# A change to a kernel

A Trainium2 kernel in raw Bass. Each change is traced through the code before it is run; then its result is given, and at the end why.

## The inputs

From the reference program:

~~~python
D_MODEL = 1024
BATCH = 1
SEQ = 256
DEPTH = 2
DEC_BATCH = 8
DEC_SEQ = 8
PAST_LEN = 1024
PAGE_SIZE = 128
N_MIXERS = 2
N_GDN_LAYERS = (DEPTH + 1) // 2
N_NSA_LAYERS = DEPTH // 2
RMS_EPS = 1e-6
GDN_QK_HEADS = 8
GDN_V_HEADS = 16
GDN_DK = 128
GDN_DV = 128
GDN_QK_DIM = GDN_QK_HEADS * GDN_DK
GDN_V_DIM = GDN_V_HEADS * GDN_DV
GDN_CONV_CH = 2 * GDN_QK_DIM + GDN_V_DIM
GDN_CONV_W = 4
GDN_CHUNK = 64
GDN_PROJ = GDN_CONV_CH + GDN_V_DIM + 2 * GDN_V_HEADS
NSA_HEADS = 16
NSA_KV_GROUPS = 4
NSA_GROUP_SIZE = NSA_HEADS // NSA_KV_GROUPS
NSA_DH = 64
NSA_Q_DIM = NSA_HEADS * NSA_DH
NSA_KV_DIM = NSA_KV_GROUPS * NSA_DH
NSA_N_KV = 6
NSA_N_GATES = 3
NSA_PROJ = NSA_Q_DIM + NSA_N_KV * NSA_KV_DIM + NSA_N_GATES * NSA_HEADS
CMP_STRIDE = 16
CMP_LEN = 2 * CMP_STRIDE
CMP_HIDDEN = 256
SEL_BLOCK = 64
SEL_TOPN = 8
WINDOW = 512
NSA_Q_BLOCK = 64
NEG_INF = -1e30
FORCE_SCORE = 1e9
D_FF = 2816
FFN_CONV_W = 3
kernel_name = "hybrid_gdn_nsa_convffn_step"
~~~

The reference program's inputs, by name, type and shape:

~~~text
x_prompt: float32 [1, 256, 1024]
x_sample: float32 [8, 8, 1024]
cache_nsa_kv: float32 [1, 80, 128, 4, 4, 64]
cache_nsa_win: float32 [1, 8, 512, 2, 4, 64]
state_gdn_s: float32 [1, 8, 16, 128, 128]
state_gdn_conv: float32 [1, 8, 3, 4096]
state_ffn_conv: float32 [2, 8, 2, 2816]
page_table: int32 [8, 8]
gdn_norm: float32 [1, 1024]
gdn_w_in: float32 [1, 1024, 6176]
gdn_conv_w: float32 [1, 4, 4096]
gdn_a_log: float32 [1, 16]
gdn_dt_bias: float32 [1, 16]
gdn_out_norm: float32 [1, 128]
gdn_w_out: float32 [1, 2048, 1024]
nsa_norm: float32 [1, 1024]
nsa_w_in: float32 [1, 1024, 2608]
nsa_cmp_pe: float32 [1, 2, 32, 64]
nsa_cmp_w1: float32 [1, 2, 32, 64, 256]
nsa_cmp_w2: float32 [1, 2, 256, 64]
nsa_w_out: float32 [1, 1024, 1024]
ffn_norm: float32 [2, 1024]
ffn_w_up: float32 [2, 1024, 5632]
ffn_conv_w: float32 [2, 3, 2816]
ffn_w_down: float32 [2, 2816, 1024]
final_norm: float32 [1024]
~~~

## The kernel

This version passes the check below. Parts that the changes do not touch are left out, as marked.

~~~python
from contextlib import ExitStack
import numpy as np
import concourse.bass as bass
from concourse import mybir
ALU = mybir.AluOpType
ACT = mybir.ActivationFunctionType
F32 = mybir.dt.float32
F32R = mybir.dt.float32r
I32 = mybir.dt.int32
AX = mybir.AxisListType
P = 128
D = 1024
KD = D // P
TP, NB, TQ = 256, 8, 8
TS = NB * TQ
T = TP + TS
# ... lines 17 to 23 left out
FF = 2816
# ... lines 25 to 27 left out
HEADS, GROUPS, DH = 16, 4, 64
REP = HEADS // GROUPS
Q_DIM = HEADS * DH
# ... lines 31 to 39 left out
PCMP = PSUB - 1
# ... lines 41 to 45 left out
RING = 4
# ... lines 47 to 135 left out
        self.sem, self.order, self.at, self.first = sem, order, 0, len(order) if lag else 1 if loop else 0
        self.index = {name: n for n, name in enumerate(order)}
        assert len(self.index) == len(order)
    def step(self, name):
        assert self.order[self.at] == name, (name, self.order[self.at])
        self.at = (self.at + 1) % len(self.order)
        return 1
    def count(self, name, it=0):
        return it * len(self.order) + self.index[name] + 1 + self.first
    def all_before(self, it, extra=0):
        return it * len(self.order) + extra + self.first
# ... lines 147 to 164 left out
def build(nc, ins, outs, where, base_cols):
    ctx = ExitStack()
    with ctx:
        def sem(name):
            return ctx.enter_context(nc.semaphore(name))
        def steps(name, order, loop=False, lag=False):
            return Steps(sem(name), order, loop, lag)
# ... lines 172 to 176 left out
        psum = ctx.enter_context(nc.psum_tensor("psum", [P, 8, 512], F32))
# ... lines 178 to 248 left out
        for tb, rows in ((0, P), (1, P), (2, TS)):
# ... lines 250 to 268 left out
        S1 = dict(pe=steps("turned", [f"g{n}" for n in range(7)] + ["sum"] + [f"g{n}" for n in range(7, NTURN)]),
                  dve=steps("turned_copied_dve", ["g0", "g2", "half0", "quarter0", "tile0", "g4", "half1", "quarter1", "tile1",
                                                  "half2", "quarter2", "tile2", "g6", "inverse"] + [f"scaled{k}" for k in range(KD)]),
                  act=steps("turned_copied_act", ["g1", "square0", "g3", "square1", "g5", "square2", "root", "g7", "g8", "g9", "g10", "g11"]))
# ... lines 273 to 287 left out
            pe.matmul(psum[:, SUM_BANK, 0:T], ones, rinv, start=True, stop=True).then_inc(pe_steps.sem, pe_steps.step("sum"))
# ... lines 289 to 370 left out
                self.pe_steps = steps(f"{name}_summed", ["sum"])
# ... lines 372 to 398 left out
                pe.matmul(psum[:, SUM_BANK, 0:T], ones, rinv, start=True, stop=True).then_inc(self.pe_steps.sem, self.pe_steps.step("sum"))
            def act_root(self, act):
                act.wait_ge(self.pe_steps.sem, self.pe_steps.count("sum"))
# ... lines 402 to 437 left out
        def stream(sp, name, source, only=None):
# ... lines 439 to 494 left out
        def multiply_unit(pe, name, i, j, tile, high, low, kn, lanes=(0, 1), from_tile=None):
            w = UNITS[name][0] + j
            pe.wait_ge(lo_done, w + 4 * i + 1)
            lo, hi = ring_lo[w % RING], (hi_wide if "down" in name else hi_ring)[w % RING]
# ... lines 499 to 562 left out
        def pe_gdn_in(pe):
# ... lines 564 to 579 left out
            for half in range(2):
                for k in range(KD):
                    cols = slice(half * VH, (half + 1) * VH)
# ... lines 583 to 681 left out
        def dve_gates(dve):
# ... lines 683 to 722 left out
            turned = psum[:, 5, 0:3 * 4 * VH].rearrange("p (u c h) -> p u c h", u=3, c=4)
# ... lines 724 to 753 left out
        W3 = 3 * P
        kS = space.take(W3)
        qS = space.take(T)
        hd = []
# ... lines 758 to 765 left out
        ktok = space.take(3, P)
# ... lines 767 to 771 left out
        row_src = [hd[h]["rows"][32 * h:32 * h + VH] for h in range(2)]
        row_ones = [ones[32 * h:32 * h + VH, :] for h in range(2)]
        o_heads = qkv[:, 2 * QKH:, :]
        SMALL, LEVELS = 5, 7
        head_size = 320 + 3 * W3 + 3 * T + W3 + 2 * P + NB * P + 6 * P
        pair_of = lambda at, n: space.take(2, head_size, off=scratch + W3 + T)[:, :, at:at + n].rearrange("p h (c q j) -> p h c q j", q=4, j=32)
        at_blocks, bts_blocks = pair_of(T + W3, W3), pair_of(T + 2 * W3, W3)
        compact = [const("spare")[:, 192 * x:192 * (x + 1)] for x in range(4)]
# ... lines 780 to 786 stand in the diff
            dve=steps("core_dve", both(["bts", "d", "cd", "at1"]) + ["atc", "ya", "yb", "x0"] + both(["at2"])
# ... lines 788 to 795 stand in the diff
        w1 = space.take(2, 16, CHID, off=at)
# ... lines 797 to 800 left out
        TURNED = 2
        turned = [space.take(4 * P, off=at + x * 4 * P) for x in range(TURNED)]
        turned_low = [rounded(f"turned_low{x}", turned[x]) for x in range(TURNED)]
        at += TURNED * 4 * P
        turned_high = [rounded(f"turned_high{x}", space.take(4 * P, off=o)) for x, o in ((0, at), (1, where["spare"][0] + 768))]
# ... lines 806 to 818 left out
        cmp_out = [sem("compressed_keys_stored"), sem("compressed_values_stored")]
# ... lines 820 to 827 stand in the diff
# ... lines 828 to 830 left out
            def load_raw(g, v, x, taken=None):
                for n in range(2 * NPG):
                    page = sp.value_load(pages_sb[0:1, bass.ds(2 * NPG * g + NB * NPG * v + n, 1)], min_val=0, max_val=NPOOL - 1)
                    if n == 0 and taken is not None:
                        sp.wait_ge(C["pe"].sem, taken)
                    src = kv_sub[bass.ds(page, 1)].rearrange("o n s c -> (o n) s c")[:, 8 * x:8 * x + 8, v * KV_DIM:(v + 1) * KV_DIM]
                    sp.dma_start(raw[x][8 * n:8 * n + 8], src).then_inc(raw_in[x], 16)
            def store_pair(g, v):
                i = g + 4 * v
                for h in range(2):
# ... lines 841 to 847 stand in the diff
                    sp.dma_start(cv_dram[:, bass.ds(2 * g, 2), :], cv_stage).then_inc(cmp_out[1], 16)
            def next_raw(g, v, x, i):
                load_raw(g, v, x, taken=C["pe"].count(f"t{4 * x + 3}", i))
            def load_w1_values(m):
                sp.wait_ge(C["pe"].sem, C["pe"].count(f"u{m}", 3))
                rows = ins["nsa_cmp_w1"][0, 1].rearrange("s d h -> (s d) h").rearrange("(a c p) h -> c p a h", p=P, a=2)
                sp.dma_start(w1[:, 0].rearrange("p (a c) h -> p c a h", a=2)[:, m], rows[m]).then_inc(w1_values_in[m], 16)
            new = outs["gdn_s_sample"].rearrange("l b h k v -> (l h) k b v")
            first = outs["gdn_s_prompt"].rearrange("l b h k v -> (l b h) k v")
            for x in range(2):
                load_raw(0, 0, x)
            for v in range(2):
# ... lines 860 to 867 left out
# ... lines 868 to 874 stand in the diff
# ... lines 875 to 881 left out
        def pe_bias_columns(pe):
            pe.wait_ge(bias_act, 1)
            for t in range(2):
# ... lines 885 to 921 stand in the diff
                        for e in range(2):
                            g = 2 * x + e
                            last = pe.matmul(psum[64 * e:64 * e + DH, T_BANK, x * NC2:(x + 1) * NC2], w2_cmp[:, t, :],
                                             cmp_hid[t][:, group_at(g):group_at(g) + NC2], start=(t == 0), stop=(t == 1))
            else:
                for g in range(GROUPS):
                    for t in range(2):
                        for b in range(2):
# ... lines 930 to 1005 stand in the diff
                    pe.wait_ge(dve_steps.sem, dve_steps.count(ready, i))
                    pe.matmul(psum[0:32, bank, 4 * P - 8:4 * P], compact[1 if name == "cp" else 3][:, 0:32], ident[:, 0:8], start=True, stop=True)
                    for h, c in blocks_of:
                        for q in range(4):
# ... lines 1010 to 1021 stand in the diff
                    pe.wait_ge(dve_steps.sem, dve_steps.count(f"Y{h}" if k == SMALL else f"x{k - 1}{h}", i))
# ... lines 1023 to 1029 stand in the diff
                        pe.wait_ge(dve_steps.sem, dve_steps.count(f"p{k}{h}", i))
                        for c0, n in chunk[:2]:
                            last = pe.matmul(psum[:, A_BANK[h], c0:c0 + n], d["Y"][:, c0:c0 + P], d["P"][:, c0:c0 + n], start=True, stop=True)
                        last.then_inc(pe_steps.sem, pe_steps.step(f"x{k}{h}"))
                for h in range(2):
# ... lines 1035 to 1038 left out
                    for c0, n in chunk[:2]:
# ... lines 1040 to 1047 stand in the diff
                for u in range(3):
                    last = pe.transpose(psum[:, A_BANK[h], u * P:(u + 1) * P], hd[h]["v"][:, u * P:(u + 1) * P], ident)
# ... lines 1050 to 1056 stand in the diff
                for b in range(4):
                    for x in range(2):
                        for e in range(2):
                            last = pe.matmul(psum[64 * x + 32 * e:64 * x + 32 * e + 32, B_BANK[h], 3 * P:4 * P], kqmask[:, e, b, x, :],
                                             hd[h]["S0"][:, 4 * e + b, :], start=(b == 0), stop=(b == 3))
                last.then_inc(pe_steps.sem, pe_steps.step(f"ks{h}"))
            for h in range(2):
                d = hd[h]
                pe.wait_ge(dve_steps.sem, dve_steps.count(f"rs{h}", i))
                pe.wait_ge(act_steps.sem, act_steps.count(f"r{h}", i))
# ... lines 1067 to 1073 stand in the diff
                pe.wait_ge(act_steps.sem, act_steps.count(f"qs{h}", i))
                pe.matmul(psum[:, B_BANK[h], 0:P], d["kdec"][:, 0, :], d["vn"][:, 0, :], start=True, stop=True).then_inc(pe_steps.sem, pe_steps.step(f"s1{h}"))
            turn_rows(pe, i, 7)
            for h in range(2):
# ... lines 1078 to 1089 stand in the diff
                pe.matmul(psum[:, B_BANK[h], 3 * P:4 * P], d["kdec"][:, 1, :], d["vn"][:, 1, :], start=True, stop=True).then_inc(pe_steps.sem, pe_steps.step(f"s2{h}"))
            for h in range(2):
                d, o = hd[h], psum[:, A_BANK[h], :]
                pe.matmul(o[:, 0:P], d["vn"][:, 0, :], d["qkd"][:, 0:P], start=True, stop=True)
                pe.matmul(o[:, P:TP], d["vn"][:, 1, :], d["qkd"][:, P:TP], start=True, stop=False)
# ... lines 1095 to 1101 stand in the diff
                pe.wait_ge(act_steps.sem, act_steps.count(f"o{h}", i))
                pe.wait_ge(dve_steps.sem, dve_steps.count(f"s2{h}", i))
                for x, b in ((0, A_BANK[h]), (1, B_BANK[h])):
# ... lines 1105 to 1114 stand in the diff
            act.wait_ge(bias_pe, 1)
            act.copy(bias_rows, psum[:, 6, 0:CHID]).then_inc(bias_act, 1)
            act.wait_ge(bias_pe, 2)
            act.copy(pe_bias, psum[:, 4, 0:4]).then_inc(bias_act, 1)
# ... lines 1119 to 1155 stand in the diff
                for u in range(3):
                    r = P if u < 2 else TS
                    last = act.activation(hd[h]["R"][0:r, u, :], psum[0:r, A_BANK[h], u * P:(u + 1) * P], ACT.Copy,
                                          scale=gtok[0:r, u, C_B, bass.ds(2 * i + h, 1)])
                last.then_inc(act_steps.sem, act_steps.step(f"r{h}"))
            for h in range(2):
# ... lines 1162 to 1169 stand in the diff
            act.wait_ge(S5["pool"].sem, S5["pool"].count("kmask", i))
            for x in ("k", "q"):
# ... lines 1172 to 1178 stand in the diff
            dve_steps, pe_steps, act_steps, pool_steps = S5["dve"], S5["pe"], S5["act"], S5["pool"]
            dve.sem_inc(dve_steps.sem, dve_steps.first - 4)
            for h in range(2):
                rows_of(dve, 0, h).then_inc(dve_steps.sem, 2)
            dve.memset(kS[:, T:W3], 0.0).then_inc(pads, 1)
            for h in hd:
                for name in ("v", "at", "bts", "Y"):
                    dve.memset(h[name][:, T:W3], 0.0).then_inc(pads, 1)
# ... lines 1187 to 1190 left out
            with dve.Fori(0, QKH) as i:
                for h in range(2):
                    dve.wait_ge(pe_steps.sem, pe_steps.count(f"rows{h}", i))
                    dve.tensor_tensor(hd[h]["bts"][:, 0:T], psum[:, B_BANK[h], 0:T], const("strict3"), ALU.mult).then_inc(dve_steps.sem, dve_steps.step(f"bts{h}"))
# ... lines 1195 to 1197 left out
                        last = dve.tensor_scalar(hd[h]["dec"][:, c0:c0 + n], psum[:, A_BANK[h], c0:c0 + n], col(P, u, C_G, i, h), 0.0,
                                                 ALU.subtract, ALU.min)
# ... lines 1200 to 1202 left out
                    dve.tensor_tensor(hd[h]["dec"], hd[h]["dec"], const("causal3"), ALU.mult).then_inc(dve_steps.sem, dve_steps.step(f"cd{h}"))
# ... lines 1204 to 1206 left out
                        dve.wait_ge(pe_steps.sem, pe_steps.count("gram", i))
# ... lines 1208 to 1258 left out
                        dve.tensor_tensor(pair(hd[h]["P"][:, 0:n]), pair(psum[:, A_BANK[h], 0:n]),
                                          const(f"level{k}").unsqueeze(1).to_broadcast([P, 2, P]), ALU.mult).then_inc(dve_steps.sem, dve_steps.step(f"p{k}{h}"))
# ... lines 1261 to 1279 left out
                for h in range(2):
                    dve.wait_ge(pe_steps.sem, pe_steps.count(f"ks1{h}", i))
                    dve.scalar_tensor_tensor(out=hd[h]["R"][:, 1, :], in0=psum[:, B_BANK[h], P:2 * P], scalar=col(P, 1, C_N, i, h),
                                                    in1=hd[h]["R"][:, 1, :], op0=ALU.mult, op1=ALU.add).then_inc(dve_steps.sem, dve_steps.step(f"r1{h}"))
                for h in range(2):
                    dve.wait_ge(pe_steps.sem, pe_steps.count(f"v1{h}", i))
                    dve.tensor_copy(hd[h]["vn"][:, 1, :], psum[:, B_BANK[h], 2 * P:3 * P]).then_inc(dve_steps.sem, dve_steps.step(f"vn1{h}"))
                for h in range(2):
# ... lines 1288 to 1290 left out
                    dve.scalar_tensor_tensor(out=hd[h]["S"][:, 1, :], in0=hd[h]["S"][:, 0, :], scalar=hd[h]["egc"][:, TP - 1:TP],
                                                    in1=psum[:, B_BANK[h], 3 * P:4 * P], op0=ALU.mult, op1=ALU.add).then_inc(dve_steps.sem, dve_steps.step(f"s2{h}"))
# ... lines 1293 to 1295 left out
                for h in range(2):
                    dve.wait_ge(pe_steps.sem, pe_steps.count(f"snew{h}", i))
                    dve.wait_ge(pool_steps.sem, pool_steps.count(f"s0g{h}", i))
# ... lines 1299 to 1310 stand in the diff
        def split_w1(pool, v, m):
            part = lambda ap: ap.rearrange("p (a c) h -> p c a h", a=2)[:, m]
            if v:
                pool.wait_ge(w1_values_in[m], 16)
# ... lines 1315 to 1331 stand in the diff
                last = pool.tensor_tensor(kqmask[:, :, :, x, :], four.unsqueeze(1).to_broadcast([P, 2, 4, 32]),
                                          src[:, TP:T].rearrange("p (e c) -> p e c", e=2).unsqueeze(2).to_broadcast([P, 2, 4, 32]), ALU.mult)
            last.then_inc(pool_steps.sem, pool_steps.step("kmask"))
            pool.wait_ge(state_out, STATES * i + 16)
# ... lines 1336 to 1351 stand in the diff
        SPREAD_BANKS = (4, 5, 6, 7)
        S6 = dict(pe=steps("gate_norm_pe", [f"sum{g}" for g in range(8)] + [f"wide{j}" for j in range(VH)]),
                  act=steps("gate_norm_act", [f"sq{g}" for g in range(8)] + ["root"]),
# ... lines 1355 to 1357 left out
        def act_gate_norm(act):
            for g in range(8):
                if g >= 2:
                    act.wait_ge(S6["pe"].sem, S6["pe"].count(f"sum{g - 2}"))
# ... lines 1362 to 1416 left out
        def ffn_stage(l, norm, next_norm):
# ... lines 1418 to 1426 left out
            rows = space.take(FF, parts=18, off=dead)
# ... lines 1428 to 1446 left out
            def pe(eng):
                def unit(i, j, from_tile=None):
                    multiply_unit(eng, up, i, j, tile, h_high, lambda k: low_rounded[:, k, :], KD, from_tile=from_tile)
                def turn_tail(i, j, done):
# ... lines 1451 to 1453 left out
                    ins_ = eng.transpose(psum[0:nt, 4, j * P:(j + 1) * P], tails[:, j, 0:nt], ident)
# ... lines 1455 to 1568 left out
        def nsa_stages():
# ... lines 1570 to 1607 left out
            def stream_in(sp):
                w0 = UNITS["nsa_in"][0]
                w = ins["nsa_w_in"][0].rearrange("(k p) n -> p k n", p=P)
                for n in range(10):
                    sp.wait_ge(unit_done, w0 + n - RING + 1)
                    sl = slot(w0 + n)[:, 0:KD * 256]
                    if n < 4:
                        c0 = (n // 2) * 512 + (n % 2) * P
                        views = [(sl.rearrange("p (k r h d) -> p k r h d", k=KD, r=2, h=2)[:, :, r, h, :],
                                  w[:, :, c0 + 256 * h + DH * r:c0 + 256 * h + DH * (r + 1)]) for h in range(2) for r in range(2)]
                    else:
                        c0 = Q_DIM + (n - 4) * 256
# ... lines 1620 to 1875 left out
            X_BANK, T_BANK_K, Y_BANK, Z_BANK, P_BANK = (0, 1, 2), 3, 4, 5, (6, 7)
# ... lines 1877 to 2370 left out
            def copy(eng, kind):
                for n in range(6):
                    if n % 2 == (kind == "dve"):
                        dst, src = y[:, n // 2, 512 * (n % 2):512 * (n % 2) + 512], psum[:, Y_BANK[n], :]
                        scale = inv_rows[:, n // 2:n // 2 + 1]
                        ins_ = eng.tensor_scalar(dst, src, scale, None, ALU.mult) if kind == "dve" else eng.activation(dst, src, ACT.Copy, scale=scale)
                        ins_.then_inc(s[kind].sem, s[kind].step(f"g{n}"))
# ... lines 2378 to 2594 left out
def kernel(**inputs):
# ... lines 2596 to 2607 left out
    outs = {name: nc.dram_tensor(f"out_{name}_dram", shape, _mybir.dt.float32, kind="ExternalOutput").ap()
# ... lines 2609 to 2612 left out
~~~

## The check

Each version is built for the chip and then run in the instruction-level simulator with its race detector on. The run must end, and the outputs must be finite and agree with the reference within bounds. A version can fail by a data race, a semaphore race, a deadlock, NaN or inf, wrong values, a read of memory that it has not written, or a refusal by the build. The simulator fills memory that was never written with NaN and refuses most reads of bytes that still belong to an earlier tile. The race detector takes semaphore waits and drains, with what follows from them, as order. Queue order serves between TensorE's matmuls and transposes, except in the row-tile case below; on another engine it does not order a compute instruction's write after an earlier compute instruction's read, whatever the distance. It also counts as data races, when nothing orders them, two engines on one PSUM bank and 32-partition quadrant, reads included; two matmuls from different row tiles of one tiling mode into one bank and quadrant; and two Pool instructions in which different Q7 cores both read or both write the same 16 partitions, the cores being counted from each operand's start partition. A wait on an engine's compute instruction covers its earlier compute instructions. Most reads of SBUF or PSUM bytes last written under another tensor's name are refused, padding included.

## Change 1, to the kernel above

~~~diff
--- before.py
+++ after.py
@@ -780,7 +780,7 @@
         at_c, X_c, Y_c, P_c = (x.rearrange("p (h c j) -> p h c j", h=2, c=3) for x in compact)
         both = lambda names: [f"{x}{h}" for x in names for h in range(2)]
         S5 = dict(
-            pe=steps("core_pe", ["gram0", "ktok", "gram"] + both(["rows"])
+            pe=steps("core_pe", ["gram0", "gram"] + both(["rows"]) + ["ktok"]
                      + [f"{x}{k}" for k in range(1, SMALL) for x in ("cp", "cx")]
                      + [f"{x}{k}{h}" for k in range(SMALL, LEVELS) for x in "pxy" for h in range(2) if not (x == "x" and k == LEVELS - 1)]
                      + both(["vtok", "ks", "v0", "s1", "ks1", "v1", "s2", "o"]) + both(["snew"]), lag=True),
@@ -788,8 +788,8 @@
                       + ["cp1"] + both(["qkd"]) + ["cx1", "cy1"] + both(["qd"]) + [f"{x}{k}" for k in range(2, SMALL) for x in ("cp", "cx", "cy")]
                       + both(["X", "Y"]) + [f"{x}{k}{h}" for k in range(SMALL, LEVELS) for x in "pxy" for h in range(2) if not (x == "x" and k == LEVELS - 1)]
                       + both(["rs", "vn0", "vns", "s1", "r1", "vn1", "s2", "row"]) + both(["snew"]), lag=True),
-            act=steps("core_act", both(["v"]) + ["ktok"] + both(["egc", "dec", "kdec", "r"]) + both(["qs"]) + both(["o"]) + ["k", "q"], lag=True),
-            pool=steps("core_pool", ["lo0", "lo1", "kmask"] + [f"lo{m}" for m in range(2, 7)] + ["s0g0", "s0g1", "lo7", "spread0", "spread1"], lag=True))
+            act=steps("core_act", both(["egc", "dec"]) + ["ktok"] + both(["v", "kdec", "r"]) + both(["qs"]) + both(["o"]) + ["k", "q"], lag=True),
+            pool=steps("core_pool", ["lo1", "kmask"] + [f"lo{m}" for m in range(2, 7)] + ["s0g0", "s0g1", "lo7", "spread0", "spread1", "lo0next"], lag=True))
         NC2 = 2 * NCMP
         UNITS_CMP = NB
         at = idle_at
@@ -820,8 +820,20 @@
         raw_in = [sem("raw_first_half_in"), sem("raw_second_half_in")]
         bias_pe, bias_act = sem("pe_bias_product"), sem("pe_bias_copied")
         C = dict(
-            pe=steps("cmp_pe", ["t0", "t1", "u0"] + [x for m in range(2, 8) for x in (f"t{m}", f"u{m - 1}")] + ["h0", "u7", "o"], lag=True),
-            act=steps("cmp_act", [f"{x}{m}" for m in range(8) for x in "cr"] + ["h0", "h1", "s"], loop=True))
+            pe=steps("cmp_pe", ["t1", "u0", "o_prev", "t2", "u1"] + [x for m in range(3, 8) for x in (f"t{m}", f"u{m - 1}")] + ["t0next", "h0", "u7"], lag=True),
+            act=steps("cmp_act", ["c1", "r1", "s_prev"] + [f"{x}{m}" for m in range(2, 8) for x in "cr"] + ["c0next", "r0next", "h0", "h1"], lag=True))
+        def c_count(eng, name, u):
+            if name in ("t0", "c0", "r0"):
+                if isinstance(u, int) and u == 0:
+                    return C[eng].first - (name == "c0")
+                return C[eng].count(f"{name}next", u - 1)
+            if name in ("o", "s"):
+                if isinstance(u, int) and u == UNITS_CMP - 1:
+                    return C[eng].all_before(UNITS_CMP, 1)
+                return C[eng].count(f"{name}_prev", u + 1)
+            return C[eng].count(name, u)
+        def low_rows_count(m, u):
+            return S5["pool"].count("lo0next", u - 1) if m == 0 else S5["pool"].count(f"lo{m}", u)
         H_BANK, T_BANK = (5, 6), 7
         def sp_compress(sp):
             sp.wait_ge(ab_done, 1)
@@ -841,7 +853,7 @@
                     sp.wait_ge(S5["dve"].sem, S5["dve"].count(f"snew{h}", i))
                     sp.dma_start(new[bass.ds(2 * i + h, 1)].rearrange("o k b v -> (o k) b v"), hd[h]["S0"]).then_inc(state_out, 16)
                     sp.dma_start(first[bass.ds(2 * i + h, 1)].rearrange("o k v -> (o k) v"), hd[h]["S"][:, 1, :]).then_inc(state_out, 16)
-                sp.wait_ge(C["act"].sem, C["act"].count("s", i))
+                sp.wait_ge(C["act"].sem, c_count("act", "s", i))
                 if v == 0:
                     sp.dma_start(ck_dram[:, :, bass.ds(NC2 * g, NC2)], ck_stage).then_inc(cmp_out[0], 16)
                 else:
@@ -868,7 +880,7 @@
                 store_pair(3, v)
                 if v == 0:
                     next_raw(0, 1, 1, 3)
-            sp.wait_ge(C["pe"].sem, C["pe"].count("o", UNITS_CMP - 1))
+            sp.wait_ge(C["pe"].sem, c_count("pe", "o", UNITS_CMP - 1))
         bias_rows = const("spare")[:, 768:768 + CHID]
         def pe_bias_products(pe):
             pe.wait_ge(w1_in, 48)
@@ -885,37 +897,50 @@
                 for odd in range(2):
                     last = pe.matmul(psum[:, 4, t:4:2], bias_rows[:, t * P:(t + 1) * P], ident[:, 32 * odd:32 * odd + 65:64], start=(odd == 0), stop=(odd == 1))
             last.then_inc(bias_pe, 1)
-        def turn_rows(pe, u, m):
+        def turn_rows(pe, u, m, first=False):
             if m % 4 == 0:
                 pe.wait_ge(raw_in[m // 4], 256 * (u + 1))
-            pe.wait_ge(C["act"].sem, C["act"].count(f"c{m - 1}", u) if m else C["act"].all_before(u))
+            if m == 0:
+                if not first:
+                    pe.wait_ge(C["act"].sem, c_count("act", "c7", u - 1))
+            elif m == 2 and not first:
+                pe.wait_ge(C["act"].sem, c_count("act", "s", u - 1))
+            else:
+                pe.wait_ge(C["act"].sem, c_count("act", f"c{m - 1}", u))
             for j in range(4):
                 c0 = (j % 2) * P
                 last = pe.transpose(psum[:, T_BANK, j * P:(j + 1) * P], raw[m // 4][:, 2 * (m % 4) + j // 2, c0:c0 + P], ident)
-            last.then_inc(C["pe"].sem, C["pe"].step(f"t{m}"))
+            last.then_inc(C["pe"].sem, C["pe"].step(f"t{m}" if m else "t0next") if m or not first else 1)
         HIGH_FIRST = ([(t, half, part) for t in range(2) for half in range(2) for part in ("low_weights", "high_weights")]
                       + [(t, half, "low_rows") for t in range(2) for half in range(2)])
-        def hidden_part(pe, u, v, n):
+        def hidden_part(pe, u, v, n, none_follows=None):
             m, piece = n // 4, n % 4
             if piece == 0:
                 pe.wait_ge(w1_split, 8 * v + m + 1)
-                pe.wait_ge(C["act"].sem, C["act"].count(f"r{m}", u))
+                pe.wait_ge(C["act"].sem, c_count("act", f"r{m}", u))
+                if m == 0:
+                    pe.wait_ge(C["act"].sem, c_count("act", "h1", u - 1))
             for t, half, part in HIGH_FIRST[3 * piece:3 * piece + 3]:
                 if part == "low_rows" and t == 0 and half == 0:
-                    pe.wait_ge(S5["pool"].sem, S5["pool"].count(f"lo{m}", u))
+                    pe.wait_ge(S5["pool"].sem, low_rows_count(m, u))
                 weights = w1_low if part == "low_weights" else w1_high
                 rows = (turned_low if part == "low_rows" else turned_high)[m % TURNED][:, 8 * half:8 * half + 4 * NC2]
                 last = pe.matmul(psum[:, H_BANK[t], 0:4 * NC2], weights[:, 8 * half + m, t * P:(t + 1) * P], rows,
                                  start=(m == 0 and half == 0 and part == "low_weights"), stop=(m == 7 and half == 1 and part == "low_rows"))
                 if part == "low_rows" and half == 1:
                     if t == 1:
-                        last.then_inc(C["pe"].sem, C["pe"].step(f"u{m}"))
+                        done = C["pe"].step(f"u{m}")
+                        if none_follows:
+                            done += C["pe"].step(none_follows)
+                        last.then_inc(C["pe"].sem, done)
                     elif m == 7:
                         last.then_inc(C["pe"].sem, C["pe"].step("h0"))
         def group_at(g):
             return (4 * (g % 2) + 2 * (g // 2)) * NCMP
-        def compressed_rows(pe, u, v):
-            pe.wait_ge(C["act"].sem, C["act"].count("h1", u))
+        def compressed_rows(pe, u, v, last_unit=False):
+            pe.wait_ge(C["act"].sem, c_count("act", "h1", u))
+            if not last_unit:
+                pe.wait_ge(C["act"].sem, c_count("act", "c1", u + 1))
             if v == 0:
                 for x in range(GROUPS // 2):
                     for t in range(2):
@@ -930,76 +955,87 @@
                             c0 = group_at(g) + b * NCMP
                             last = pe.matmul(psum[64 * b:64 * b + NCMP, T_BANK, g * DH:(g + 1) * DH], cmp_hid[t][:, c0:c0 + NCMP],
                                              w2_cmp[:, 2 + t, :], start=(t == 0), stop=(t == 1))
-            last.then_inc(C["pe"].sem, C["pe"].step("o"))
-        def copy_turned_rows(act, u, m):
-            act.wait_ge(C["pe"].sem, C["pe"].count(f"t{m}", u))
-            act.wait_ge(C["pe"].sem, C["pe"].count(f"u{m - 2}", u) if m >= 2 else C["pe"].count(f"u{m + 6}", u - 1))
+            last.then_inc(C["pe"].sem, 1 if last_unit else C["pe"].step("o_prev"))
+        def copy_turned_rows(act, u, m, first=False, none_follow=()):
+            act.wait_ge(C["pe"].sem, c_count("pe", f"t{m}", u))
+            act.wait_ge(C["pe"].sem, c_count("pe", f"u{m - 2}", u) if m >= 2 else c_count("pe", f"u{m + 6}", u - 1))
+            step = lambda x: 1 if first else C["act"].step(f"{x}{m}" if m else f"{x}0next")
             for s2 in range(2):
                 for g2 in range(2):
                     src = psum[64 * g2:64 * g2 + DH, T_BANK, 256 * s2:256 * (s2 + 1)].rearrange("p (x n) -> p n x", x=4)
                     dst = turned[m % TURNED][64 * s2:64 * s2 + DH].rearrange("p (n g x) -> p n g x", g=2, x=4)[:, :, g2, :]
                     last = act.copy(dst, src)
-            last.then_inc(C["act"].sem, C["act"].step(f"c{m}"))
-            act.wait_ge(C["act"].sem, C["act"].count(f"c{m}", u))
-            act.copy(turned_high[m % TURNED], turned[m % TURNED]).then_inc(C["act"].sem, C["act"].step(f"r{m}"))
+            last.then_inc(C["act"].sem, step("c"))
+            act.wait_ge(C["act"].sem, c_count("act", f"c{m}", u))
+            act.copy(turned_high[m % TURNED], turned[m % TURNED]).then_inc(C["act"].sem, step("r") + sum(C["act"].step(x) for x in none_follow))
         def hidden_silu(act, u, v, t):
             act.wait_ge(C["pe"].sem, C["pe"].count("h0" if t == 0 else "u7", u))
-            act.wait_ge(C["pe"].sem, C["pe"].count("o", u - 1))
+            act.wait_ge(C["pe"].sem, c_count("pe", "o", u - 1))
             act.activation(cmp_hid[t].rearrange("p (x n) -> p x n", x=8), psum[:, H_BANK[t], 0:4 * NC2].rearrange("p (n x) -> p x n", x=8), ACT.Silu, bias=pe_bias[:, 2 * v + t:2 * v + t + 1]).then_inc(C["act"].sem, C["act"].step(f"h{t}"))
-        def stage_compressed(act, g, u, v):
-            act.wait_ge(C["pe"].sem, C["pe"].count("o", u))
+        def stage_compressed(act, g, u, v, last_unit=False):
+            act.wait_ge(C["pe"].sem, c_count("pe", "o", u))
             act.wait_ge(cmp_out[v], 16 * (g + 1))
             if v == 0:
                 ins_ = act.copy(ck_stage, psum[:, T_BANK, 0:2 * NC2].rearrange("p (a b) -> p a b", a=2))
             else:
                 for b in range(2):
                     ins_ = act.copy(cv_stage[:, b, :], psum[64 * b:64 * b + NCMP, T_BANK, 0:KV_DIM])
-            ins_.then_inc(C["act"].sem, C["act"].step("s"))
+            ins_.then_inc(C["act"].sem, 1 if last_unit else C["act"].step("s_prev"))
         state_in, state_out, pads = sem("states_in"), sem("states_out"), sem("core_pads")
         GQ_BANK, A_BANK, B_BANK = 0, (1, 3), (2, 4)
         G_COLS, Q_COLS = slice(P * 3, P * 3 + TS), slice(P * 3 + TS, P * 4)
         STATES = 64
         def pe_core(pe):
             pe.sem_inc(S5["pe"].sem, S5["pe"].first)
-            pe.sem_inc(C["pe"].sem, C["pe"].first)
+            pe.sem_inc(C["pe"].sem, C["pe"].first - 1)
             pe.wait_ge(pads, 11)
             pe_bias_columns(pe)
             pe.wait_ge(bias_act, 2)
-            for v in range(2):
-                with pe.Fori(0, 4) as g:
-                    pe_core_pair(pe, g + 4 * v, v)
-        def pe_core_pair(pe, i, v):
+            turn_rows(pe, 0, 0, first=True)
+            pe_core_pair(pe, 0, 0, "first")
+            with pe.Fori(1, 4) as i:
+                pe_core_pair(pe, i, 0)
+            pe_core_pair(pe, 4, 1)
+            with pe.Fori(5, 7) as i:
+                pe_core_pair(pe, i, 1)
+            pe_core_pair(pe, 7, 1, "last")
+            compressed_rows(pe, 7, 1, last_unit=True)
+        def pe_core_pair(pe, i, v, place=None):
+            before = 0 if place != "first" and (v == 0 or isinstance(i, int) and i == 4) else 1
             pe_steps, dve_steps, act_steps, pool_steps = S5["pe"], S5["dve"], S5["act"], S5["pool"]
             chunk = [(0, P), (P, P), (TP, TS)]
             def fill(lo, hi):
                 for n in range(lo, hi):
-                    hidden_part(pe, i, v, n)
+                    hidden_part(pe, i, v, n, {("first", 3): "o_prev", ("last", 27): "t0next"}.get((place, n)))
             pe.wait_ge(act_steps.sem, act_steps.count("q", i - 1))
             pe.wait_ge(dve_steps.sem, dve_steps.count("qkd1", i - 1))
             for rhs, b in ((kS, 0), (qS, 1)):
                 for c0, n in chunk[:2]:
                     last = pe.matmul(psum[:, GQ_BANK, b * TP + c0:b * TP + c0 + n], kS[:, c0:c0 + P], rhs[:, c0:c0 + n], start=True, stop=True)
             last.then_inc(pe_steps.sem, pe_steps.step("gram0"))
+            turn_rows(pe, i, 1)
+            fill(0, 1)
             pe.wait_ge(dve_steps.sem, dve_steps.all_before(i))
+            for rhs, cols in ((kS, G_COLS), (qS, Q_COLS)):
+                last = pe.matmul(psum[:, A_BANK[0], cols], kS[:, TP:TP + P], rhs[:, TP:T], start=True, stop=True)
+            last.then_inc(pe_steps.sem, pe_steps.step("gram"))
+            for q, banks in ((0, A_BANK), (1, B_BANK)):
+                for h in range(2):
+                    last = pe.matmul(psum[:, banks[h], 0:T], row_ones[h], row_src[h][:, q, :], start=True, stop=True)
+                    if q == 1:
+                        last.then_inc(pe_steps.sem, pe_steps.step(f"rows{h}"))
+            fill(1, 4)
+            if place != "first":
+                compressed_rows(pe, i - 1, before)
+            pe.wait_ge(dve_steps.sem, dve_steps.count("bts1", i))
             for u in range(3):
                 last = pe.transpose(psum[:, B_BANK[1], u * P:(u + 1) * P], kS[:, u * P:(u + 1) * P], ident)
             last.then_inc(pe_steps.sem, pe_steps.step("ktok"))
-            for rhs, cols in ((kS, G_COLS), (qS, Q_COLS)):
-                last = pe.matmul(psum[:, A_BANK[0], cols], kS[:, TP:TP + P], rhs[:, TP:T], start=True, stop=True)
-            last.then_inc(pe_steps.sem, pe_steps.step("gram"))
-            turn_rows(pe, i, 0)
-            pe.wait_ge(dve_steps.sem, dve_steps.all_before(i))
-            for q, banks in ((0, A_BANK), (1, B_BANK)):
-                for h in range(2):
-                    if q == 1 and h == 1:
-                        pe.wait_ge(act_steps.sem, act_steps.count("ktok", i))
-                    last = pe.matmul(psum[:, banks[h], 0:T], row_ones[h], row_src[h][:, q, :], start=True, stop=True)
-                    if q == 1:
-                        last.then_inc(pe_steps.sem, pe_steps.step(f"rows{h}"))
-            turn_rows(pe, i, 1)
-            fill(0, 4)
-            turn_rows(pe, i, 2)
-            fill(4, 8)
+            turn_rows(pe, i, 2, first=place == "first")
+            fill(4, 10)
+            turn_rows(pe, i, 3)
+            fill(10, 12)
+            pe.wait_ge(act_steps.sem, act_steps.count("ktok", i))
             for k in range(1, SMALL):
                 blocks_of = [(h, c) for h in range(2) for c in range(3 if k < 3 else 2)]
                 for name, bank, a, b, ready in (("cp", B_BANK[0], at_c, X_c, "x0" if k == 1 else f"cy{k - 1}"), ("cx", B_BANK[1], Y_c, P_c, f"cp{k}")):
@@ -1010,12 +1046,11 @@
                             r = slice(32 * q, 32 * q + 32)
                             last = pe.matmul(psum[r, bank, 32 * (3 * h + c):32 * (3 * h + c) + 32], a[r, h, c, :], b[r, h, c, :], start=True, stop=True)
                     last.then_inc(pe_steps.sem, pe_steps.step(f"{name}{k}"))
-                    n = 8 + 2 * (k - 1) + (name == "cx")
-                    if n % 4 == 1:
-                        turn_rows(pe, i, 3 + (n - 8) // 4)
+                    n = 12 + 2 * (k - 1) + (name == "cx")
                     fill(n, n + 1)
-            turn_rows(pe, i, 5)
-            fill(16, 18)
+                    if n in (13, 17):
+                        turn_rows(pe, i, 4 if n == 13 else 5)
+            fill(20, 21)
             for k in range(SMALL, LEVELS):
                 for h in range(2):
                     d = hd[h]
@@ -1023,7 +1058,7 @@
                     for c0, n in chunk[:2]:
                         last = pe.matmul(psum[:, A_BANK[h], c0:c0 + n], d["at"][:, c0:c0 + P], d["X"][:, c0:c0 + n], start=True, stop=True)
                     last.then_inc(pe_steps.sem, pe_steps.step(f"p{k}{h}"))
-                fill(18 if k == SMALL else 20, 19 if k == SMALL else 21)
+                fill(21 if k == SMALL else 23, 22 if k == SMALL else 24)
                 if k < LEVELS - 1:
                     for h in range(2):
                         d = hd[h]
@@ -1040,8 +1075,8 @@
                         last = pe.matmul(psum[:, B_BANK[h], c0:c0 + n], d["P"][:, c0:c0 + P], d["Y"][:, c0:c0 + n], start=True, stop=True)
                     last.then_inc(pe_steps.sem, pe_steps.step(f"y{k}{h}"))
                 if k == SMALL:
-                    fill(19, 20)
                     turn_rows(pe, i, 6)
+                    fill(22, 23)
             for h in range(2):
                 pe.wait_ge(act_steps.sem, act_steps.count(f"v{h}", i))
                 pe.wait_ge(dve_steps.sem, dve_steps.count(f"p{LEVELS - 1}{h}", i))
@@ -1050,7 +1085,7 @@
                 last.then_inc(pe_steps.sem, pe_steps.step(f"vtok{h}"))
             for h in range(2):
                 if h == 0:
-                    fill(21, 22)
+                    fill(24, 25)
                     pe.wait_ge(pool_steps.sem, pool_steps.count("kmask", i))
                     pe.wait_ge(state_in, 32 * (i + 1))
                 pe.wait_ge(dve_steps.sem, dve_steps.count(f"y{LEVELS - 1}{h}", i))
@@ -1067,7 +1102,7 @@
                 pe.matmul(psum[:, A_BANK[h], 0:P], d["Y"][:, 0:P], d["R"][:, 0, :], start=True, stop=True)
                 last = pe.matmul(psum[0:TS, A_BANK[h], P:2 * P], d["Y"][0:TS, TP:T], d["R"][0:TS, 2, :], start=True, stop=True)
                 last.then_inc(pe_steps.sem, pe_steps.step(f"v0{h}"))
-            fill(22, 24)
+            fill(25, 27)
             for h in range(2):
                 d = hd[h]
                 pe.wait_ge(dve_steps.sem, dve_steps.count(f"vn0{h}", i))
@@ -1078,12 +1113,14 @@
                 d = hd[h]
                 pe.wait_ge(dve_steps.sem, dve_steps.count(f"s1{h}", i))
                 pe.matmul(psum[:, B_BANK[h], P:2 * P], kS[:, P:2 * P], d["S"][:, 0, :], start=True, stop=True).then_inc(pe_steps.sem, pe_steps.step(f"ks1{h}"))
-            fill(24, 26)
+            fill(27, 28)
             for h in range(2):
                 d = hd[h]
                 pe.wait_ge(dve_steps.sem, dve_steps.count(f"r1{h}", i))
                 pe.matmul(psum[:, B_BANK[h], 2 * P:3 * P], d["Y"][:, P:2 * P], d["R"][:, 1, :], start=True, stop=True).then_inc(pe_steps.sem, pe_steps.step(f"v1{h}"))
-            fill(26, 28)
+            if place != "last":
+                turn_rows(pe, i + 1, 0)
+            fill(28, 30)
             for h in range(2):
                 d = hd[h]
                 pe.wait_ge(dve_steps.sem, dve_steps.count(f"vn1{h}", i))
@@ -1095,7 +1132,7 @@
                 pe.matmul(o[:, P:TP], d["S"][:, 0, :], d["qd"][:, P:TP], start=False, stop=True)
                 last = pe.matmul(o[:, TP:T], d["vn"][:, 2, :], d["qkd"][:, TP:T], start=True, stop=True)
                 last.then_inc(pe_steps.sem, pe_steps.step(f"o{h}"))
-            fill(28, 32)
+            fill(30, 32)
             for h in range(2):
                 d = hd[h]
                 pe.wait_ge(pool_steps.sem, pool_steps.count(f"spread{h}", i))
@@ -1105,10 +1142,9 @@
                     r = slice(32 * x, 32 * x + 32)
                     last = pe.matmul(psum[:, b, :], d["kdec"][r, 2, :], d["spread"][r].rearrange("p a b -> p (a b)"), start=True, stop=True)
                 last.then_inc(pe_steps.sem, pe_steps.step(f"snew{h}"))
-            compressed_rows(pe, i, v)
         def act_core(act):
             act.sem_inc(S5["act"].sem, S5["act"].first - 2)
-            act.sem_inc(C["act"].sem, 1)
+            act.sem_inc(C["act"].sem, C["act"].first - 2)
             act.sem_inc(state_out, 16)
             act.sem_inc(cmp_out[0], 16)
             act.sem_inc(cmp_out[1], 16)
@@ -1119,37 +1155,47 @@
             act.wait_ge(bias_act, 2)
             for x in ("k", "q"):
                 take(act, 0, x).then_inc(S5["act"].sem, 1)
-            for v in range(2):
-                with act.Fori(0, 4) as g:
-                    act_core_pair(act, g, g + 4 * v, v)
+            copy_turned_rows(act, 0, 0, first=True)
+            act_core_pair(act, 0, 0, 0, "first")
+            with act.Fori(1, 4) as i:
+                act_core_pair(act, i, i, 0)
+            act_core_pair(act, 4, 4, 1)
+            with act.Fori(5, 7) as i:
+                act_core_pair(act, i - 4, i, 1)
+            act_core_pair(act, 3, 7, 1, "last")
+            stage_compressed(act, 3, 7, 1, last_unit=True)
         def take(act, i, x):
             if x == "k":
                 return act.copy(kS[:, 0:T], one(qkv[:, bass.ds(QKH + i, 1), :]))
             return act.copy(qS, one(qkv[:, bass.ds(i, 1), :]))
-        def act_core_pair(act, g, i, v):
+        def act_core_pair(act, g, i, v, place=None):
             act_steps, dve_steps, pe_steps = S5["act"], S5["dve"], S5["pe"]
+            copy_turned_rows(act, i, 1, none_follow=("s_prev",) if place == "first" else ())
+            for h in range(2):
+                act.wait_ge(pe_steps.sem, pe_steps.count(f"rows{h}", i))
+                act.wait_ge(S5["pool"].sem, S5["pool"].all_before(i))
+                act.activation(hd[h]["egc"], psum[:, A_BANK[h], 0:T], ACT.Exp).then_inc(act_steps.sem, act_steps.step(f"egc{h}"))
+            if isinstance(i, int) and i == 4:
+                stage_compressed(act, 3, 3, 0)
+            elif place != "first":
+                stage_compressed(act, g - 1, i - 1, v)
+            for h in range(2):
+                act.wait_ge(dve_steps.sem, dve_steps.count(f"d{h}", i))
+                act.activation(hd[h]["dec"], hd[h]["dec"], ACT.Exp).then_inc(act_steps.sem, act_steps.step(f"dec{h}"))
+            act.wait_ge(pe_steps.sem, pe_steps.count("ktok", i))
+            act.copy(ktok, psum[:, B_BANK[1], 0:W3].rearrange("p (u c) -> p u c", u=3)).then_inc(act_steps.sem, act_steps.step("ktok"))
+            copy_turned_rows(act, i, 2)
             act.wait_ge(S5["pool"].sem, S5["pool"].count("spread1", i - 1))
             act.wait_ge(pe_steps.sem, pe_steps.all_before(i))
             for h in range(2):
                 act.copy(hd[h]["v"][:, 0:T], one(qkv[:, bass.ds(2 * QKH + 2 * i + h, 1), :])).then_inc(act_steps.sem, act_steps.step(f"v{h}"))
-            act.wait_ge(pe_steps.sem, pe_steps.count("ktok", i))
-            act.copy(ktok, psum[:, B_BANK[1], 0:W3].rearrange("p (u c) -> p u c", u=3)).then_inc(act_steps.sem, act_steps.step("ktok"))
-            copy_turned_rows(act, i, 0)
-            for h in range(2):
-                act.wait_ge(pe_steps.sem, pe_steps.count(f"rows{h}", i))
-                act.wait_ge(S5["pool"].sem, S5["pool"].all_before(i))
-                act.activation(hd[h]["egc"], psum[:, A_BANK[h], 0:T], ACT.Exp).then_inc(act_steps.sem, act_steps.step(f"egc{h}"))
-            for h in range(2):
-                act.wait_ge(dve_steps.sem, dve_steps.count(f"d{h}", i))
-                act.activation(hd[h]["dec"], hd[h]["dec"], ACT.Exp).then_inc(act_steps.sem, act_steps.step(f"dec{h}"))
-            copy_turned_rows(act, i, 1)
-            copy_turned_rows(act, i, 2)
+            copy_turned_rows(act, i, 3)
             act.wait_ge(act_steps.sem, act_steps.count("ktok", i))
             for h in range(2):
                 for u in range(3):
                     last = act.activation(hd[h]["kdec"][:, u, :], ktok[:, u, :], ACT.Copy, scale=gtok[:, u, C_E, bass.ds(2 * i + h, 1)])
                 last.then_inc(act_steps.sem, act_steps.step(f"kdec{h}"))
-            for m in range(3, 6):
+            for m in range(4, 7):
                 copy_turned_rows(act, i, m)
             for h in range(2):
                 act.wait_ge(pe_steps.sem, pe_steps.count(f"vtok{h}", i))
@@ -1162,8 +1208,9 @@
                 act.wait_ge(pe_steps.sem, pe_steps.count(f"ks{h}", i))
                 act.activation(hd[h]["vn"][TS:P, 2, :], psum[TS:P, B_BANK[h], 3 * P:4 * P], ACT.Copy,
                                scale=gtok[TS:P, 2, C_N, bass.ds(2 * i + h, 1)]).then_inc(act_steps.sem, act_steps.step(f"qs{h}"))
-            copy_turned_rows(act, i, 6)
-            copy_turned_rows(act, i, 7)
+            copy_turned_rows(act, i, 7, none_follow=("c0next", "r0next") if place == "last" else ())
+            if place != "last":
+                copy_turned_rows(act, i + 1, 0)
             for h in range(2):
                 act.wait_ge(pe_steps.sem, pe_steps.count(f"o{h}", i))
                 act.copy(one(o_heads[:, bass.ds(2 * i + h, 1), :]), psum[:, A_BANK[h], 0:T]).then_inc(act_steps.sem, act_steps.step(f"o{h}"))
@@ -1172,7 +1219,6 @@
                 take(act, i + 1, x).then_inc(act_steps.sem, act_steps.step(x))
             hidden_silu(act, i, v, 0)
             hidden_silu(act, i, v, 1)
-            stage_compressed(act, g, i, v)
         def rows_of(dve, i, h):
             return dve.tensor_scalar(row_src[h], rows4[:, 0:2, :], ident[0:VH, bass.ds(2 * i + h, 1)], None, ALU.mult)
         def dve_core(dve):
@@ -1299,12 +1345,14 @@
                     x = hd[h]["S0"].rearrange("p (x a) b -> p x (a b)", x=2)
                     dve.tensor_tensor(x, x, psum[:, A_BANK[h]:A_BANK[h] + 2, :], ALU.add).then_inc(dve_steps.sem, dve_steps.step(f"snew{h}"))
         def pool_core(pool):
-            pool.sem_inc(S5["pool"].sem, S5["pool"].first)
-            for v in range(2):
-                if v:
-                    pool_core_pair(pool, 0, 4, 1, split=True)
-                with pool.Fori(v, 4) as g:
-                    pool_core_pair(pool, g, g + 4 * v, v)
+            pool.sem_inc(S5["pool"].sem, S5["pool"].first - 1)
+            low_rows(pool, 0, 0).then_inc(S5["pool"].sem, 1)
+            with pool.Fori(0, 4) as i:
+                pool_core_pair(pool, i, 0)
+            pool_core_pair(pool, 4, 1, split=True)
+            with pool.Fori(5, 7) as i:
+                pool_core_pair(pool, i, 1)
+            pool_core_pair(pool, 7, 1, is_last=True)
             pool.wait_ge(state_out, STATES * QKH + 16)
             for v in range(2):
                 pool.wait_ge(cmp_out[v], 8 * UNITS_CMP + 16)
@@ -1315,17 +1363,19 @@
             pool.tensor_copy(part(w1_high), part(w1[:, 0])).then_inc(w1_rounded, 1)
             pool.wait_ge(w1_rounded, 8 * v + m + 1)
             pool.tensor_tensor(part(w1_low), part(w1[:, 0]), part(w1_high), ALU.subtract).then_inc(w1_split, 1)
-        def pool_core_pair(pool, g, i, v, split=False):
-            def low_rows(m):
+        def low_rows(pool, u, m):
+            pool.wait_ge(C["act"].sem, c_count("act", f"r{m}", u))
+            return pool.tensor_tensor(turned_low[m % TURNED], turned[m % TURNED], turned_high[m % TURNED], ALU.subtract)
+        def pool_core_pair(pool, i, v, split=False, is_last=False):
+            def low_part_of(m):
                 if split:
                     split_w1(pool, v, m)
-                pool.wait_ge(C["act"].sem, C["act"].count(f"r{m}", i))
-                pool.tensor_tensor(turned_low[m % TURNED], turned[m % TURNED], turned_high[m % TURNED], ALU.subtract).then_inc(
-                    pool_steps.sem, pool_steps.step(f"lo{m}"))
+                low_rows(pool, i, m).then_inc(pool_steps.sem, pool_steps.step(f"lo{m}"))
             pool_steps, dve_steps, pe_steps, act_steps = S5["pool"], S5["dve"], S5["pe"], S5["act"]
             st = ins["state_gdn_s"].rearrange("l b h k v -> (l h) k b v")
-            low_rows(0)
-            low_rows(1)
+            if split:
+                split_w1(pool, v, 0)
+            low_part_of(1)
             pool.wait_ge(act_steps.sem, act_steps.count("q", i - 1))
             for x, src in ((0, kS), (1, qS)):
                 four = const("col_seq").rearrange("p (b c) -> p b c", b=NB)[:, 0:4, 0:32]
@@ -1336,16 +1386,18 @@
             for h in range(2):
                 pool.dma_start(hd[h]["S0"], st[bass.ds(2 * i + h, 1)].rearrange("o k b v -> (o k) b v")).then_inc(state_in, 16)
             for m in range(2, 7):
-                low_rows(m)
+                low_part_of(m)
             for h in range(2):
                 pool.wait_ge(pe_steps.sem, pe_steps.count(f"ks{h}", i))
                 pool.tensor_tensor(hd[h]["S0"], hd[h]["S0"],
                                    hd[h]["egc"][:, TP + TQ - 1:T:TQ].unsqueeze(2).to_broadcast([P, NB, P]), ALU.mult).then_inc(pool_steps.sem, pool_steps.step(f"s0g{h}"))
-            low_rows(7)
+            low_part_of(7)
             for h in range(2):
                 pool.wait_ge(dve_steps.sem, dve_steps.count(f"vns{h}", i))
                 pool.tensor_tensor(hd[h]["spread"][0:TS], hd[h]["vn"][0:TS, 2, :].unsqueeze(1).to_broadcast([TS, 4, P]),
                                    const("tok_four", TS).unsqueeze(2).to_broadcast([TS, 4, P]), ALU.mult).then_inc(pool_steps.sem, pool_steps.step(f"spread{h}"))
+            if not is_last:
+                low_rows(pool, i + 1, 0).then_inc(pool_steps.sem, pool_steps.step("lo0next"))
         space.at = scratch
         sq6 = [space.take(2, T) for _ in range(2)]
         inv16 = space.take(T, parts=VH)
~~~

### Trace

1. Hunks in order.
   - S5 orders: pe moves `ktok` after `rows`; act becomes egc, dec, ktok, v, kdec; pool drops `lo0` and ends with `lo0next` (13 names).
   - C orders: pe 18 names with `o_prev` and `t0next`; act 19 names with `s_prev`, `c0next`, `r0next`, now `lag`. `c_count` and `low_rows_count` are new.
   - SP: the waits for `s` and `o` are renamed through `c_count`.
   - PE helpers: `turn_rows`, `hidden_part` and `compressed_rows` get new waits on bank 7 and banks 5 and 6.
   - ACT helpers: `copy_turned_rows`, `hidden_silu` and `stage_compressed`.
   - `pe_core`: unit 0 is peeled, then loops 1..3, unit 4, loop 5..6, unit 7. The output product moves into the next pair, and t0 of the next unit into this pair.
   - `act_core` and `pool_core` get the same rotation. Of its pairs, the pool splits w1 only in pair 4.

2. C pe trace order. The indices are t1 0, u0 1, o_prev 2, t2 3, u1 4, t3 5, u2 6, up to t7 13, u6 14, t0next 15, h0 16, u7 17. The pair issues t1, then n=0..3 (u0), o_prev, t2, n=4..9 (u1 at n=7), t3, n=10,11 (u2). The small loop gives n=12,13, t4, n=14,15 (u3), n=16,17, t5, n=18,19 (u4). Then come n=20,21, t6, n=22,23 (u5), n=24..26, t7, n=27 (u6), t0next, n=28..31 (h0 then u7). Every `step` assertion holds. In the first pair, n=3 steps u0 and o_prev with +2; in the last, n=27 steps u6 and t0next with +2.

3. C pe values. `sem_inc(first - 1)` gives 17 and the first t0 gives 18, and `c_count("pe","t0",0)` is 18. t1 of unit 0 is 19. ACT's wait for u6 of unit -1 is 15 and for u7 of unit -1 is 18; both are reached. After eight pairs the value is 162, and the final product makes it 163. `all_before(8, 1)` is 144+1+18 = 163, which matches.

4. C act values. The start is 17; c0 gives 18 (`first - 1`) and r0 gives 19 (`first`). The first pair's c1 is 20, and r1 plus s_prev gives 22. A middle pair runs c1, r1, s_prev, c2..r7, c0next, r0next, h0, h1, as listed. The last pair's r7 adds 3. The end is 171, plus 1 is 172, equal to 152+1+19. PE's wait for h1 of unit -1 is 19, already reached by r0.

5. Pool values. `first - 1` is 12, and the low part of unit 0 makes 13. `count("lo0next", -1)` is -13+12+1+13 = 13. The last pair skips `lo0next`; no printed wait asks for `all_before(8)` on that semaphore. Left-out stages are not judged.

6. Does bank 7 collide between the products and the turns? `compressed_rows(i-1)` waits for `c1` of unit i, the ACT read of t1. t2 waits for `s` of unit i-1, which is `s_prev` in this pair, the ACT read of the product. t0next waits for c7. The final product waits for h1 of unit 7, and that ACT instruction follows c7. In the first pair t2 waits for c1. The very first t0 has no ACT wait of its own, but `pads` at 11 and `bias_act` at 2 precede it and cover earlier DVE and ACT work. No pair is left open.

7. Banks 5 and 6: n=0 writes bank 5 with `start`. The added wait for `h1` of u-1 covers both silu reads. The silu writes `cmp_hid` after `o_prev(u)`, so the previous product has read it.

8. Turned buffers. c0 of i+1 writes `turned[0]` after u6(i). u6 waited for r6 and lo6, so the ACT and Pool reads are done. m=1 waits for u7(i-1). The Pool write of `turned_low[0]` waits for r0(i+1), itself behind u6(i). `turned_high` follows the same chain.

9. Is bank 4 safe for the moved `ktok`? rows1 writes it, DVE's bts1 reads it, and the added wait `count("bts1", i)` precedes the transposes. ACT copies it, and the `ktok` wait now stands before the small levels, where `cx` writes bank 4. `cp` uses bank 2, guarded by x0. rows1 itself no longer waits for ktok, but `all_before(i)` and ACT's q(i-1) cover the readers of the previous pair.

10. Row tiles: rows h=1 uses rows 32..47 into banks 3 and 4, and the previous pair's snew used another row tile in bank 3. DVE `all_before(i)` stands between. Closed.

11. ACT reorder. The `egc` write comes before the PE `all_before(i)` wait, but rows(i) sits behind DVE `all_before(i)`, and the Pool wait is kept. The `ktok` write follows a PE instruction that waited for q(i-1), so the kdec reads of i-1 are done. `v` keeps its two waits, and they also precede kdec, whose last reader is snew(i-1). vtok waits for v explicitly. The later o write over the same `qkv` bytes follows vtok. All ordered.

12. Is there a cycle through SP? `store_pair(i)` issues both state DMAs and then waits for s of unit i, produced in pair i+1. Pool there needs `state_out` at 64(i+1)+16, issued before that wait. The product needs t1, m=0 and c1 only, hence raw[0] and lo0next. Raw[1] is needed only at t4; `next_raw(0, 1, 1, 3)` after `store_pair(3, 0)` waits for t7 of unit 3, fine. The load of raw[0] for the next unit must stand ahead of that pair's store, and for unit 4 ahead of the w1 load that waits for u7 of unit 3. Those lines are left out; it waits only on t3, and nothing printed puts it later.

13. Cross-engine cycle inside a pair. ACT after qs wants t7, then t0next. PE reaches t0next after v1, whose DVE r1 needs ks1 and the ACT r values, all earlier. lo7 needs s0g after ks. lo0next needs r0(i+1), and spread precedes it. PE's `snew` waits only for spread. m=2's r2 needs ACT past `ktok`, issued before t2; lo2 is asked for at n=10. No cycle.

14. Value indices. `before` is 0 for i=1..4 and 1 for 5..7. Stage calls use g-1, i-1, with (3,3,0) at pair 4 and (2,6,1) at pair 7; `cmp_out` waits are 16, 32, 48, 64 per kind. Pair 4 splits m=0, then m=1 on; `w1_split` 9 is asked for by unit 4's m=0. Each `w1_values_in[m]` sits behind u{m} of unit 3, so the overwritten weights are spent.

15. Raw loads: t0next waits for 256(i+2) on `raw_in[0]`; the following load waits for t3(i+1), so increments of two loads never mix.

16. Weighing: the counts, banks and buffers all close. The riskiest new access is the product of unit i-1 into bank 7 between t1 and t2, closed by `c_count("act", "c1", u + 1)` and the `s` wait in `turn_rows`. The remaining doubt is the unprinted SP order. The forecast is a pass.

Verdict before the run: it passes the check (chance of passing: 80 in 100).

### Result

The version passed the check. It also gave the right result on a Trainium2 chip.

## Why change 1 passed

A near version failed with a semaphore race:

~~~text
SemaphoreRace: Activation (I-11071) waits for semaphore $158 cmp_pe >= 16, which can be met by PE (I-4094) (incremented it to 16) and also by PE (I-4095) (incremented it to 18): on hardware the wait may pass after either.
~~~

From that version to this one (the hunks that bear on the fault; 10 others are left out):

~~~diff
--- before.py
+++ after.py
@@ -825,6 +825,10 @@
         def c_count(eng, name, u):
             if name in ("t0", "c0", "r0"):
+                if isinstance(u, int) and u == 0:
+                    return C[eng].first - (name == "c0")
                 return C[eng].count(f"{name}next", u - 1)
             if name in ("o", "s"):
+                if isinstance(u, int) and u == UNITS_CMP - 1:
+                    return C[eng].all_before(UNITS_CMP, 1)
                 return C[eng].count(f"{name}_prev", u + 1)
             return C[eng].count(name, u)
@@ -926,5 +930,8 @@
                 if part == "low_rows" and half == 1:
                     if t == 1:
-                        last.then_inc(C["pe"].sem, C["pe"].step(f"u{m}"))
+                        done = C["pe"].step(f"u{m}")
+                        if none_follows:
+                            done += C["pe"].step(none_follows)
+                        last.then_inc(C["pe"].sem, done)
                     elif m == 7:
                         last.then_inc(C["pe"].sem, C["pe"].step("h0"))
@@ -981,10 +988,9 @@
         def pe_core(pe):
             pe.sem_inc(S5["pe"].sem, S5["pe"].first)
-            pe.sem_inc(C["pe"].sem, C["pe"].first - 3)
+            pe.sem_inc(C["pe"].sem, C["pe"].first - 1)
             pe.wait_ge(pads, 11)
             pe_bias_columns(pe)
             pe.wait_ge(bias_act, 2)
             turn_rows(pe, 0, 0, first=True)
-            pe.sem_inc(C["pe"].sem, 2)
             pe_core_pair(pe, 0, 0, "first")
             with pe.Fori(1, 4) as i:
@@ -1001,5 +1007,5 @@
             def fill(lo, hi):
                 for n in range(lo, hi):
-                    hidden_part(pe, i, v, n)
+                    hidden_part(pe, i, v, n, {("first", 3): "o_prev", ("last", 27): "t0next"}.get((place, n)))
             pe.wait_ge(act_steps.sem, act_steps.count("q", i - 1))
             pe.wait_ge(dve_steps.sem, dve_steps.count("qkd1", i - 1))
@@ -1022,7 +1028,4 @@
             if place != "first":
                 compressed_rows(pe, i - 1, before)
-            else:
-                C["pe"].step("o_prev")
-                pe.sem_inc(C["pe"].sem, 1)
             pe.wait_ge(dve_steps.sem, dve_steps.count("bts1", i))
             for u in range(3):
@@ -1145,5 +1145,5 @@
         def act_core(act):
             act.sem_inc(S5["act"].sem, S5["act"].first - 2)
-            act.sem_inc(C["act"].sem, C["act"].first - 4)
+            act.sem_inc(C["act"].sem, C["act"].first - 2)
             act.sem_inc(state_out, 16)
             act.sem_inc(cmp_out[0], 16)
@@ -1157,5 +1157,4 @@
                 take(act, 0, x).then_inc(S5["act"].sem, 1)
             copy_turned_rows(act, 0, 0, first=True)
-            act.sem_inc(C["act"].sem, 2)
             act_core_pair(act, 0, 0, 0, "first")
             with act.Fori(1, 4) as i:
~~~

The weak place is the seeding of `cmp_pe` around unit 0. The version seeds with `pe.sem_inc(C["pe"].sem, C["pe"].first - 1)`, which gives 17. The last t0 transpose brings 18, and `c_count("pe", "t0", 0)` returns `first`, 18. No bare increment follows t0, so 18 means that the transposes are complete.

The near version seeded 15 and awaited `count("t0next", -1)`, which is -18+15+1+18 = 16. It then issued `pe.sem_inc(C["pe"].sem, 2)` directly after `turn_rows`. The message names exactly these values: >= 16, met at 16 (likely the last transpose) and at 18 (likely the bare increment). The Trainium skill's PSUM page states the rule for a sequencer increment: it waits only for dispatch, not completion, of earlier engine instructions. The seed's 15 plus 2 could pass the wait while the transposes are in flight.

The same pattern stood on the ACT side (`sem_inc(..., 2)` after c0 and r0) and at the skipped `o_prev`. There a bare +1 could lift 19 to 20, the value awaited for u0. The version folds `o_prev` into u0's own increment, 19 to 21. Those two sites were not reported by a run.

The trace in hindsight. Steps 3 and 4 decided it: their seeds and counts recompute correctly. They check that values are reached, not which kind of instruction reaches them, so the point the near version failed on was not stated.

Step 12 is false in "The product needs t1, m=0 and c1 only": `compressed_rows` also waits for h1 of the previous unit, and on PE it stands behind the DVE `all_before(i)` wait. For unit 4, m=0 also waits for `w1_split` at 9, hence for the SP load behind `w1_values_in[0]`, which must be issued before the store of unit 3 waits for `s`. The deadlock conclusion still holds.

Step 13 is false in "PE's `snew` waits only for spread": the printed code also waits for ACT's `o{h}` and DVE's `s2{h}`. ACT's `o{h}` now stands behind the copy of t0next, but PE issues t0next before `snew`, so no cycle follows.

Step 12's load order rested on left-out SP lines; the pass settles that for the simulator, and the right result was also given on the chip.

To carry over. When a rotated pipeline skips a step in its first or last trip, check that no bare `sem_inc` after an engine instruction can meet a wait meant for that instruction; its increment should ride on the engine instruction, stand ahead of it in the seed with the awaited value raised to match, or be ordered after that instruction's own increment or after the wait.
